# A change to a kernel

A Trainium2 kernel in raw Bass. Each change is traced through the code before it is run; then its result is given, and at the end why.

## The inputs

From the reference program:

~~~python
D_MODEL = 1024
BATCH = 1
SEQ = 1024
DEPTH = 1
DEC_BATCH = 1
DEC_SEQ = 64
PAST_LEN = 512
CHUNK = 64
Q_BLOCK = 128
N_MEM = 256
EPS = 1e-6
BRANCH_W = D_MODEL // 2
N_BRANCH = 3
SB_HEADS = 8
SB_DIM = BRANCH_W // SB_HEADS
SB_W = SB_HEADS * SB_DIM
GLA_HEADS = 4
GLA_DK = 64
GLA_DV = BRANCH_W // GLA_HEADS
GLA_K = GLA_HEADS * GLA_DK
GLA_V = GLA_HEADS * GLA_DV
GLA_RANK = 16
GLA_TAU = 16.0
MEM_HEADS = 4
MEM_DIM = BRANCH_W // MEM_HEADS
MEM_W = MEM_HEADS * MEM_DIM
SPLITS = (SB_W, SB_W, SB_W, GLA_K, GLA_K, GLA_V, GLA_RANK, GLA_V, MEM_W, N_BRANCH * D_MODEL)
IN_W = SB_W * 3 + GLA_K * 2 + GLA_V * 2 + GLA_RANK + MEM_W + N_BRANCH * D_MODEL
N_GROUPS = 4
EXPERTS_PER_GROUP = 8
N_EXPERTS = N_GROUPS * EXPERTS_PER_GROUP
TOP_K = 2
D_EXPERT = D_MODEL // 2
MOE_BLOCK = 128
kernel_name = 'hybrid_stream_sb_gla_hmoe_step'
~~~

The reference program's inputs, by name, type and shape:

~~~text
x_prompt: float32 [1, 1024, 1024]
x_sample: float32 [1, 64, 1024]
mem_prompt: float32 [1, 256, 1024]
cache_sb_k: float32 [1, 1, 512, 8, 64]
cache_sb_v: float32 [1, 1, 512, 8, 64]
state_gla: float32 [1, 1, 4, 64, 128]
cache_mem_k: float32 [1, 1, 256, 4, 128]
cache_mem_v: float32 [1, 1, 256, 4, 128]
norm_mix: float32 [1, 1024]
w_in: float32 [1, 1024, 6672]
w_gla_a2: float32 [1, 16, 256]
b_gla_a: float32 [1, 256]
gla_norm: float32 [1, 512]
norm_mem: float32 [1, 1024]
w_mem_kv: float32 [1, 1024, 1024]
w_branch: float32 [1, 3, 512, 1024]
w_out: float32 [1, 1024, 1024]
norm_ffn: float32 [1, 1024]
w_coarse: float32 [1, 1024, 4]
b_coarse: float32 [1, 4]
w_fine: float32 [1, 4, 1024, 8]
b_fine: float32 [1, 4, 8]
w_e_gate: float32 [1, 32, 1024, 512]
w_e_up: float32 [1, 32, 1024, 512]
w_e_down: float32 [1, 32, 512, 1024]
norm_final: float32 [1024]
~~~

## The kernel

This version passes the check below. Parts that the changes do not touch are left out, as marked.

~~~python
from contextlib import ExitStack
import concourse.bass as bass
from concourse import mybir
F32 = mybir.dt.float32
F32R = mybir.dt.float32r
BF16 = mybir.dt.bfloat16
I32 = mybir.dt.int32
U32 = mybir.dt.uint32
ACT = mybir.ActivationFunctionType
ALU = mybir.AluOpType
AX = mybir.AxisListType
P = 128
D = 1024
KC = D // P
SEQ, DEC = 1024, 64
T = SEQ + DEC
NT = 9
FULL = SEQ // P
GROUPS = [(0, 384), (384, 384), (768, 320)]
WIDE = [(0, 512), (512, 512), (1024, 64)]
PAST, NMEM, CH = 512, 256, 64
EPS = 1e-6
SBH, SBD = 8, 64
BW = 512
# ... lines 25 to 27 left out
RANK, TAU = 16, 16.0
# ... lines 29 to 33 left out
def rows_of(t):
    return P if t < FULL else DEC
# ... lines 36 to 47 left out
    for i, (wh, wl, xh, xl) in enumerate(parts):
        nc.tensor.matmul(out, wl, xh, start=(opens and i == 0), stop=False)
        nc.tensor.matmul(out, wh, xl, start=False, stop=False)
        last = nc.tensor.matmul(out, wh, xh, start=False, stop=(closes and i == len(parts) - 1))
    return last
def build(nc, io, stop_after=99):
# ... lines 54 to 58 left out
    htd = nc.dram_tensor("ffn_rows", (T, D), F32).ap()
    ysd = nc.dram_tensor("expert_rows", (SLOTS, D), F32).ap()
    slot_tok = nc.dram_tensor("slot_token", (SLOTS + 2 * P, 1), I32).ap()
    uid = [0]
    def at(name, shape, dt, off):
        uid[0] += 1
        return nc.alloc_sbuf_tensor_at(f"{name}_{uid[0]}", shape, dt, offset=BASE + off)
    BASE = 16512
    TW = T * 4
    XH, XL = 0, KC * TW
    OS = 2 * KC * TW
    OG, OM = OS + 4 * TW, OS + 8 * TW
    RING = OS + 12 * TW
    CON = RING + 9 * 4096
    R2 = CON + 4096
# ... lines 74 to 79 stand in the diff
    ident = at("ident", [P, P], F32, CON)
    below = at("below", [P, P], F32, CON + 512)
    above = at("above", [P, P], F32, CON + 1024)
    ones = at("ones", [P, P], F32, CON + 1536)
    stat = at("stat", [P, 64], F32, CON + 2048)
    nbias = at("nbias", [P, 64], F32, CON + 2304)
    glrT = at("glrT", [P, T], F32, R2)
    R3 = R2 + TW
    def sems(ctx, prefix, names):
        return [ctx.semaphore(f"{prefix}_{n}") for n in names.split()]
    HW = SBH // 2
    kTh = at("kTh", [P, HW, T], F32R, OG)
    kTl = at("kTl", [P, HW, T], F32R, OG + 4 * TW)
    vn = at("vn", [P, NT, BW], F32, OG + 8 * TW)
    Q0 = OG + 8 * TW + 18432
    qh = [at("qh", [P, T], F32R, Q0 + 2 * TW * i) for i in range(2)]
    ql = [at("ql", [P, T], F32R, Q0 + TW + 2 * TW * i) for i in range(2)]
    qbh = at("qbh", [P, P], F32R, R2 + 49152)
    qbl = at("qbl", [P, P], F32R, CON + 3360)
    assert Q0 + 4 * TW + 1024 <= CON
    whk = at("whk", [P, KC, BW], F32R, Q0)
    kn = at("kn", [P, BW], F32, Q0 + 16384)
    wrk = at("wrk", [P, KC, BW], F32, OS)
    wlk = at("wlk", [P, KC, BW], F32R, OS)
    gmix = at("gmix", [P, D], F32, R2)
    xn = at("xn", [P, D], F32, R2 + 4096)
    xt = at("xt", [P, D], F32, R2 + 8192)
    cks = at("cks", [P, 4, P], F32, R2)
    cvs = at("cvs", [P, 4, P], F32, R2 + 2048)
    ckTh = at("ckTh", [P, 512], F32R, R2 + 4096)
    ckTl = at("ckTl", [P, 512], F32R, R2 + 6144)
    wrq = at("wrq", [P, KC, P], F32, R2 + 8192)
    wlq = at("wlq", [P, KC, P], F32R, R2 + 8192)
    whq = at("whq", [P, KC, P], F32R, R2 + 12288)
    whv = at("whv", [P, KC, BW], F32R, R2 + 16384)
    wrv = at("wrv", [P, KC, BW], F32, R2 + 32768)
    wlv = at("wlv", [P, KC, BW], F32R, R2 + 32768)
    ATT0, SUF0 = R2 + 16384, R2 + 32768
    attT = [at("attT", [P, 512], F32, SUF0 + 10240 + 2048 * i) for i in range(3)]
    over = at("over", [P, T - DEC], BF16, SUF0 + 8192)
    assert SUF0 + 16384 <= R2 + 49152
    vsh = [at("vsh", [P, 3, BW], F32, Q0 + 2 * TW), at("vsh", [P, 6, BW], F32, OS + TW)]
    cvsh = at("cvsh", [P, 4, P], F32, SUF0 + 6144)
    vcol = at("vcol", [P, HW, NT], F32, CON + 3200)
# ... lines 124 to 130 stand in the diff
    ORDER = ["d", 7, 0, 6, 1, 5, 2, 4, 3]
    QSTEP = [[3, 5, 6]] + [[1, 3, 5]] * (HW - 1)
    CSTEP, SSTEP, LAG = 7, 8, 2
    NP = len(ORDER)
    rounds = [(hp, x) for hp in range(HW) for x in ORDER]
# ... lines 136 to 138 left out
    for t, (hp, x) in enumerate(rounds):
        first = fill[-1][-1] + 1 if fill else 0
        k = PAST + DEC if x == "d" else (x + 1) * P
# ... lines 142 to 155 left out
    for hp in range(HW):
        for i in range(NP):
            if i in QSTEP[hp]:
                events.append(("q", hp + 1, QSTEP[hp].index(i)))
            if i == CSTEP and hp + 1 < HW:
                events.append(("c", hp + 1, 0))
    nth = {e: i for i, e in enumerate(e for e in events if e[:2] != ("q", HW))}
    with ExitStack() as own, Stage(nc) as ctx:
        zz = [own.enter_context(nc.psum_tensor(f"scores{i}", [P, 1024], F32)) for i in range(2)]
        tb = own.enter_context(nc.psum_tensor("turned", [P, 1024], F32))
        mix = own.enter_context(nc.psum_tensor("mixed", [P, 1024], F32))
        half = lambda t, i: t[:, 512 * i:512 * i + 512]
        def extent(t, f):
            x, i = rounds[t][1], fill[t].index(f)
            if x == "d":
                return (DEC, P) if i else (P, 512)
            return P, 256 * min(2, x + 1 - 2 * i)
        OBK, PQ = half(mix, 0), half(mix, 1)
# ... lines 174 to 182 stand in the diff
            ctx, "q", "wq_in ck_in cv_in qwh qwl qprod ckturned pahigh palow glrd qbuilt")
        scored, sdone, scanned, tfilled, tcopied, used, ocopied, overlaid = sems(
            ctx, "sb", "scored sdone scanned tfilled tcopied used ocopied overlaid")
        early_in, late_in, last_in, vcol_in, vdiffed, lastdiffed, cvdiffed, vlast, vzeroed = sems(
# ... lines 187 to 197 left out
        def _(sp):
# ... lines 199 to 202 left out
            def weights(dst, c0, sem):
                for c in range(4):
                    sp.dma_start(dst[:, 2 * c:2 * c + 2, :], w_in_k[:, 2 * c:2 * c + 2, c0:c0 + BW]).then_inc(sem[c], 16)
            def column(x):
                row = vout[x * P + P - 1:x * P + P, :] if x < FULL else vouts[DEC - 1:DEC, :]
                sp.wait_ge(vstored, 16 * x + 16) if x < FULL else sp.wait_ge(vlast, 16)
# ... lines 209 to 215 left out
            def shift(dst, j0, j1, sem):
                sp.dma_start(dst[1:113, :, :], vn[0:112, j0:j1, :]).then_inc(sem, 16)
                sp.dma_start(dst[113:P, :, :], vn[112:P - 1, j0:j1, :]).then_inc(sem, 16)
                i0 = max(j0, 1)
                sp.dma_start(dst[0:1, i0 - j0:, :], vn[P - 1:P, i0 - 1:j1 - 1, :]).then_inc(sem, 16)
# ... lines 221 to 225 left out
            for t in range(NT):
# ... lines 227 to 229 left out
                if t + 2 == NT:
                    sp.wait_ge(normed, NT)
                    sp.dma_start(wrq[:, :, :], w_in_k[:, :, C_SQ:C_SQ + P]).then_inc(wq_in, 16)
# ... lines 233 to 236 left out
                sp.wait_ge(kcopied, t + 1)
                sp.dma_start(kout[t * P:t * P + P, :] if t < FULL else kouts[:, :], kn[0:r, :]).then_inc(kstored, 16)
# ... lines 239 to 241 left out
                sp.wait_ge(vcopied, t + 1)
                sp.dma_start(vout[t * P:t * P + P, :] if t < FULL else vouts[:, :],
                             vn[0:r, t, :]).then_inc(vstored if t < FULL else vlast, 16)
            last = vsh[1][:, 5, :]
            sp.dma_start(last[1:49, :], vn[0:48, FULL, :]).then_inc(last_in, 16)
            sp.dma_start(last[49:DEC, :], vn[48:DEC - 1, FULL, :]).then_inc(last_in, 16)
            sp.dma_start(last[0:1, :], cvf[PAST - 1:PAST, :]).then_inc(last_in, 16)
            cache_load(0)
            def q_load(b):
                c0 = C_SQ + b * P if b < HW else C_LR if b == HW else C_GQ
                sp.wait_ge(qprod, 3 * b)
                sp.dma_start(wrq[:, :, :], w_in_k[:, :, c0:c0 + P]).then_inc(wq_in, 16)
            q_load(1)
            column(FULL)
            for hp in range(HW - 1):
                sp.wait_ge(used, fill[NP * hp][-1] + 1)
                sp.dma_start(cks[:, :, :], ckd[:, :, (hp + 1) * P:(hp + 2) * P]).then_inc(ck_in, 16)
                sp.dma_start(cvs[:, :, :], cvd[:, :, (hp + 1) * P:(hp + 2) * P]).then_inc(cv_in, 16)
                cache_load(hp + 1)
                q_load(hp + 2)
            sp.wait_ge(kstored, 16 * NT)
# ... lines 263 to 269 stand in the diff
            q_load(HW + 1)
        @block.gpsimd
        def _(pool):
            nc.gpsimd.memset(ones[:, :], 1.0)
            nc.gpsimd.memset(ident[:, :], 0.0)
# ... lines 275 to 282 left out
            pool.sem_inc(const, 1)
            def cache_differ(hp):
                pool.wait_ge(cv_in, 64 * hp + 64)
                nc.gpsimd.tensor_tensor(cvs[:, :, :], cvsh[:, :, :], cvs[:, :, :], ALU.subtract).then_inc(cvdiffed, 1)
            pool.wait_ge(masks, 1)
            for q in (qbh, qbl):
                for u in range(2):
                    pool.drain()
                    last = nc.gpsimd.tensor_copy(q[64 * u:64 * u + 64, 64 - 64 * u:128 - 64 * u],
                                                 nbias[64 * u:64 * u + 64, :])
            last.then_inc(qbuilt, 1)
            pool.wait_ge(kcopied, NT)
            pool.drain()
            nc.gpsimd.memset(vsh[0][0:1, 0, :], 0.0).then_inc(vzeroed, 1)
            pool.wait_ge(vprod, NT)
            nc.gpsimd.memset(over[:, 0:T - DEC - P], 0.0)
            nc.gpsimd.memset(cvsh[0:1, 0, :], 0.0)
            pool.drain()
            nc.gpsimd.affine_select(out=over[:, T - DEC - P:T - DEC], in_=ones[:, :], compare_op=ALU.is_ge, fill=0.0,
                                    base=0, pattern=[[1, P]], channel_multiplier=-1)
            pool.drain()
            pool.sem_inc(overlaid, 1)
            pool.wait_ge(vlast, 16)
            pool.wait_ge(last_in, 48)
            nc.gpsimd.tensor_tensor(vn[0:DEC, FULL, :], shifted(FULL)[0:DEC, :], vn[0:DEC, FULL, :],
                                    ALU.subtract).then_inc(lastdiffed, 1)
            for hp in range(HW):
                cache_differ(hp)
        @block.tensor
        def _(pe):
            def turn_x(t):
                r = rows_of(t)
                pe.wait_ge(normed, t + 1)
                for q in range(2):
                    if t:
                        pe.wait_ge(xlow, 2 * t - 1 + q)
                    for k in range(4):
                        kk = 4 * q + k
                        last = nc.tensor.transpose(half(zz[0], q)[:, k * P:k * P + r],
                                                   xn[0:r, kk * P:(kk + 1) * P], ident[0:r, 0:r])
                    last.then_inc(xturned, 1)
            def keep(count):
# ... lines 325 to 337 stand in the diff
                last.then_inc(prod, 1)
            def turn_k(t):
                r = rows_of(t)
                pe.wait_ge(kcopied, t + 1)
                if t:
                    pe.wait_ge(klow, t)
                for hp in range(HW):
                    last = nc.tensor.transpose(OBK[:, hp * P:hp * P + r], kn[0:r, hp * P:(hp + 1) * P], ident[0:r, 0:r])
                last.then_inc(kturned, 1)
# ... lines 347 to 349 left out
                    pe.wait_ge(palow, nth[events[i - 1]] + 1)
                elif i:
                    pe.wait_ge(glrd, events[i - 1][2] + 1)
            def query(b, g):
# ... lines 354 to 359 stand in the diff
                pe.wait_ge(ck_in, 16 * hp + 16)
                if hp:
                    free_pq(("c", hp, 0))
                else:
                    pe.wait_ge(vcopied, FULL)
# ... lines 365 to 396 left out
            def turn(t, f):
                hp, x = rounds[t]
                bank = half(tb, f % 2)
# ... lines 400 to 403 left out
                if x == "d":
                    src = sfx[unit[t][0]]
# ... lines 406 to 416 left out
            def average(t, f):
                hp, x = rounds[t]
                i = fill[t].index(f)
                src = attT[f % 3]
# ... lines 421 to 429 left out
                for j in range(2 * i, min(2 * i + 2, x + 1)) if x != "d" else (range(4) if i == 0 else [4]):
                    for u in range(2):
                        U = slice(64 * u, 64 * u + 64)
                        V = slice(hp * P + 64 * u, hp * P + 64 * u + 64)
# ... lines 434 to 439 left out
                        else:
                            last = nc.tensor.matmul(OBK[U, 0:DEC], vn[0:DEC, FULL, V], src[0:DEC, U],
# ... lines 442 to 450 left out
            keep(6)
            K = lambda t: natural(t, whk, wlk, kwl, half(zz[1], t % 2), kcopied, kprod)
            V = lambda t: natural(t, whv, wlv, vwl, half(tb, t % 2), vcopied, vprod)
            for t in range(NT):
                K(t)
                if t + 1 < NT:
                    turn_x(t + 1)
                else:
                    query(0, 2)
                    turn_cache(0)
                V(t)
                turn_k(t)
            query(0, 0)
            pe.wait_ge(masks, 1)
            pe.wait_ge(klow, NT)
            pe.wait_ge(vcopied, NT)
            for t in range(NR + LAG):
                hp, i = t // NP, t % NP
# ... lines 469 to 490 left out
        def _(act):
# ... lines 492 to 502 left out
            def x_high(t):
                r = rows_of(t)
                for q in range(2):
                    act.wait_ge(xturned, 2 * t + q + 1)
                    nc.scalar.activation(xhi[:, 4 * q:4 * q + 4, t * P:t * P + r], bycol(half(zz[0], q))[:, :, 0:r],
                                         ACT.Copy).then_inc(xhigh, 1)
            def w_high(dst, src, sem, c, done):
                act.wait_ge(sem[c], 16)
                nc.scalar.activation(dst[:, 2 * c:2 * c + 2, :], src[:, 2 * c:2 * c + 2, :], ACT.Copy).then_inc(done, 1)
            def k_copy(t):
                act.wait_ge(kprod, t + 1)
                if t:
# ... lines 515 to 521 stand in the diff
                nc.scalar.activation(kTh[:, :, t * P:t * P + r], bycol(OBK)[:, :, 0:r], ACT.Copy).then_inc(khigh, 1)
            def q_split(b):
                act.wait_ge(wq_in, 16 * b + 16)
                if b:
                    act.wait_ge(qprod, 3 * b)
                nc.scalar.activation(whq[:, :, :], wrq[:, :, :], ACT.Copy).then_inc(qwh, 1)
            def q_high(b, g):
                c0, n = GROUPS[g]
                act.wait_ge(qprod, 3 * b + place_in_block(b, g) + 1)
                if b < HW:
                    if b == 1:
                        act.wait_ge(vdiffed, FULL)
                    last = nc.scalar.activation(qh[b % 2][:, c0:c0 + n], PQ[:, 0:n], ACT.Copy, scale=SBD ** -0.5)
                    if g == 2:
                        if b:
                            act.wait_ge(scored, unit[NP * (b - 1)][-1] + 1)
                        for u in range(2):
                            R = slice(64 * u, 64 * u + 64)
                            last = nc.scalar.activation(qbh[R, R], PQ[R, SEQ - c0:n], ACT.Copy, scale=SBD ** -0.5)
                    last.then_inc(pahigh, 1)
                else:
                    nc.scalar.activation(glrT[:, c0:c0 + n], PQ[:, 0:n], ACT.Copy).then_inc(glrd, 1)
            def c_high(hp):
                act.wait_ge(ckturned, hp + 1)
                nc.scalar.activation(ckTh[:, :], ckbank(hp), ACT.Copy).then_inc(pahigh, 1)
            def view(n, ap):
                return ap.rearrange("p (b c) -> p b c", b=2) if keys[n] > 576 else ap
            def scores_of(n):
                z, k = zz[lane(n)], keys[n]
                return z[:, :].rearrange("p (b c) -> p b c", b=2)[:, :, 0:k // 2] if k > 576 else z[:, 0:k]
            def rest(t):
                for n in unit[t]:
# ... lines 554 to 557 left out
            def evacuate(t, f):
# ... lines 559 to 562 left out
                nc.scalar.activation(attT[f % 3][0:r, 0:w], half(tb, f % 2)[0:r, 0:w], ACT.Copy).then_inc(tcopied, 1)
# ... lines 564 to 610 left out
        def _(ve):
# ... lines 612 to 622 left out
            def x_low(t):
                r = rows_of(t)
                for q in range(2):
                    ve.wait_ge(xhigh, 2 * t + q + 1)
                    nc.vector.tensor_tensor(xlo[:, 4 * q:4 * q + 4, t * P:t * P + r], bycol(half(zz[0], q))[:, :, 0:r],
                                            xhi[:, 4 * q:4 * q + 4, t * P:t * P + r].bitcast(F32),
                                            ALU.subtract).then_inc(xlow, 1)
            def w_low(dst, src, hi, c, high, done):
                ve.wait_ge(high, c + 1)
                nc.vector.tensor_tensor(dst[:, 2 * c:2 * c + 2, :], src[:, 2 * c:2 * c + 2, :],
                                        hi[:, 2 * c:2 * c + 2, :].bitcast(F32), ALU.subtract).then_inc(done, 1)
# ... lines 634 to 640 stand in the diff
                    ve.wait_ge(vstored, 16 * FULL)
                    ve.wait_ge(early_in, 48)
                elif j == 2:
                    ve.wait_ge(late_in, 48)
                nc.vector.tensor_tensor(vn[:, j, :], shifted(j), vn[:, j, :], ALU.subtract).then_inc(vdiffed, 1)
            def k_low(t):
                r = rows_of(t)
                ve.wait_ge(khigh, t + 1)
                nc.vector.tensor_tensor(kTl[:, :, t * P:t * P + r], bycol(OBK)[:, :, 0:r],
# ... lines 650 to 655 stand in the diff
                if b < HW:
                    ve.wait_ge(pahigh, nth["q", b, g] + 1)
                    last = nc.vector.scalar_tensor_tensor(out=ql[b % 2][:, c0:c0 + n], in0=PQ[:, 0:n], scalar=SBD ** -0.5,
                                                          in1=qh[b % 2][:, c0:c0 + n].bitcast(F32), op0=ALU.mult,
                                                          op1=ALU.subtract)
                    if g == 2:
                        for u in range(2):
                            R = slice(64 * u, 64 * u + 64)
                            last = nc.vector.scalar_tensor_tensor(out=qbl[R, R], in0=PQ[R, SEQ - c0:n], scalar=SBD ** -0.5,
                                                                  in1=qbh[R, R].bitcast(F32), op0=ALU.mult,
                                                                  op1=ALU.subtract)
                    last.then_inc(palow, 1)
            def c_low(hp):
                ve.wait_ge(pahigh, nth["c", hp, 0] + 1)
                nc.vector.tensor_tensor(ckTl[:, :], ckbank(hp), ckTh[:, :].bitcast(F32), ALU.subtract).then_inc(palow, 1)
# ... lines 671 to 680 left out
            def collect(t):
# ... lines 682 to 687 left out
                nc.vector.tensor_scalar(o_sb[:, hp, c0:c0 + w], OBK[:, 0:w], vcol[:, hp, j:j + 1], None, ALU.add).then_inc(ocopied, 1)
# ... lines 689 to 692 left out
            nc.vector.tensor_copy(identb[:, :], ident[:, :]).then_inc(masks, 1)
# ... lines 694 to 705 left out
            for t in range(NT):
                if t + 1 < NT:
                    x_low(t + 1)
                if t + 2 < NT:
# ... lines 710 to 715 stand in the diff
                k_low(t)
                if t + 2 == NT:
                    q_split(0)
            for j in range(4):
                differ(j)
            q_low(0, 0)
            differ(4)
# ... lines 723 to 784 left out
    G, E = [la, bs], [tt, qr]
# ... lines 786 to 793 left out
    with ExitStack() as own, Stage(nc) as ctx:
        pj2, qk, ub, ob = [own.enter_context(nc.psum_tensor(n, [P, 1024], F32)) for n in ("gproj", "gpair", "gupd", "gout")]
        QB = [qk[:, 0:512], qk[:, 512:1024], ub[:, 0:512], ub[:, 512:1024], qk[:, 0:512]]
        TB, VB = ob[:, 0:512], [ob[:, 512:1024], qk[:, 512:1024], ub[:, 0:512]]
        half = lambda t, i: t[:, 512 * i:512 * i + 512]
        both = lambda t: t[:, :].rearrange("p (h c) -> p h c", h=2)
        ctx.held += [w2_in, biases, gains]
        consts, g_in0, g_in1, g_in2, g_high, g_low, projected, drained, ranked, shifted, ln_done, scanned, grown, \
            qd_ready, kd_ready, ke_ready, turned, copied, paired, masked, updated, advanced, attended, squared, summed, logd, \
            rooted, normed, siged, siled, stored, st_in = sems(
# ... lines 804 to 806 left out
        row0, row1, mgain_in, msquared, mrooted, mnormed, mturned, mhigh, mlow, cache_in, scored, peaked, expd, scaled, \
            tturned, tcopied, outed, out_read, mstored = sems(
# ... lines 809 to 820 left out
        rbanks = [half(qk, 0), half(qk, 1), half(ub, 0)]
# ... lines 822 to 876 left out
        def _(pool):
            nc.gpsimd.memset(keep[:, :], 1.0)
            nc.gpsimd.tensor_tensor(osq[:, 0, 0:P], above[:, :], ident[:, :], ALU.add)
# ... lines 880 to 886 left out
            pool.drain()
            nc.gpsimd.tensor_copy(cmask[:, :], osq[:, 0, 0:P])
            pool.drain()
            pool.sem_inc(consts, 1)
# ... lines 891 to 901 stand in the diff
                memory = BLOCKS[b][0] in ("mk", "mv")
                c0, n = (0, NMEM) if memory else GROUPS[g]
                wh, wl = (ghi[b % 2], glo[b % 3]) if b else (whq, wlq)
                if b:
# ... lines 906 to 910 left out
                high = (lambda k: mhi[k // 4][:, k % 4, :]) if memory else (lambda k: xhi[:, k, c0:c0 + n])
                low = (lambda k: mlo[k // 4][:, k % 4, :]) if memory else (lambda k: xlo[:, k, c0:c0 + n])
                last = three_pass(nc, half(pj2, j % 2)[:, 0:n], [
                    (wh[:, k, :], wl[:, k, :], high(k), low(k)) for k in range(k0, k1)], k0 == 0, k1 == KC)
                if k1 == KC:
                    last.then_inc(projected, 1)
            def turn(p, kind, g):
# ... lines 918 to 928 left out
                src = ke if kind == "k" else vT[(3 * (2 * p + "ab".index(kind)) + g) % 4]
# ... lines 930 to 935 left out
            def pair(p, t):
# ... lines 937 to 1007 left out
            def memory_head(h):
# ... lines 1009 to 1024 left out
                def weigh(g):
                    c0, n = WIDE[g]
                    pe.wait_ge(tcopied, 7 * h + [4, 6, 7][g])
                    src = mn if g < 2 else cm
# ... lines 1029 to 1118 left out
        def _(act):
            nc.scalar.preload_act_table_set("natural_log_exp_and_others")
            def w_high(b):
                act.wait_ge(g_in[b % 3], 16 * ((b - 1) // 3) + 16)
                nc.scalar.activation(ghi[b % 2][:, :, :], graw[b % 3][:, :, :], ACT.Copy).then_inc(g_high, 1)
            def drain(j):
                b, g = units[j]
                kind, i = BLOCKS[b]
                c0, n = (0, NMEM) if kind in ("mk", "mv") else GROUPS[g]
                act.wait_ge(projected, j + 1)
                scale = 1.0
                if kind == "q":
                    if i:
                        act.wait_ge(qd_ready, 1)
                    dst, scale = qr[:, c0:c0 + n], CH ** -0.5
                elif kind == "k":
                    if i:
                        act.wait_ge(turned, 3)
                    dst = ke[:, c0:c0 + n]
                elif kind == "v":
                    vi = 3 * i + g
                    if vi >= 4:
                        act.wait_ge(turned, [3, 12][(vi - 4) // 6] + (vi - 4) % 6 + 1)
                    dst = vT[vi % 4][:, 0:n]
                elif kind == "mq":
                    dst, scale = mqT[:, c0:c0 + n], P ** -0.5
                    act.wait_ge(mnormed, 2)
                elif kind in ("mk", "mv"):
                    dst = (mkT if kind == "mk" else mvT)[:, :]
                elif kind == "gate":
                    dst = sg[g][:, 0:n]
                else:
                    if i < 2:
                        act.wait_ge(qd_ready, 2)
                        act.wait_ge(ke_ready, 2)
                    else:
                        act.wait_ge(siled, i - 1)
                    dst = G[i % 2][:, c0:c0 + n]
                nc.scalar.activation(dst, half(pj2, j % 2)[:, 0:n], ACT.Copy, scale=scale).then_inc(drained, 1)
# ... lines 1158 to 1212 left out
            def memory_high(t):
                for q in range(2):
                    act.wait_ge(mturned, 2 * t + q + 1)
                    nc.scalar.activation(mhi[q][:, :, t * P:(t + 1) * P], fours(QB[2 * t + q]), ACT.Copy).then_inc(mhigh, 1)
            def memory_head(h):
# ... lines 1218 to 1235 left out
                for g, (c0, n) in enumerate(WIDE):
                    act.wait_ge(outed, 3 * h + g + 1)
                    nc.scalar.activation(o_mem[:, h, c0:c0 + n], VB[g][:, 0:n], ACT.Copy).then_inc(out_read, 1)
# ... lines 1239 to 1279 left out
        def _(ve):
            nc.vector.memset(stat[:, 10:11], EPS)
            ve.drain()
            def w_low(b):
                ve.wait_ge(g_high, b)
                nc.vector.tensor_tensor(glo[b % 3][:, :, :], graw[b % 3][:, :, :], ghi[b % 2][:, :, :].bitcast(F32),
                                        ALU.subtract).then_inc(g_low, 1)
# ... lines 1287 to 1291 left out
            def scan(p):
# ... lines 1293 to 1298 left out
                nc.vector.tensor_tensor(blk(la[:, :]), blk(bs[:, :])[:, :, CH - 1:CH].to_broadcast([P, NCH, CH]),
                                        blk(bs[:, :]), ALU.subtract).then_inc(scanned, 1)
# ... lines 1301 to 1314 left out
            def copy(p, kind, g):
# ... lines 1316 to 1321 left out
                dst, src = ken if kind == "k" else gvn, half(ub, e % 2)
# ... lines 1323 to 1334 left out
            def advance(p, t):
# ... lines 1336 to 1340 left out
                for u in range(rows_of(t) // CH):
                    c = 2 * t + u
                    src, dst = (c, c + 1) if c < 16 else (17, 18)
                    ve.drain()
                    nc.vector.scalar_tensor_tensor(out=S[:, dst, :], in0=S[:, src, :], scalar=dec[:, p, c:c + 1],
                                                   in1=half(ub, u)[:, 0:P], op0=ALU.mult, op1=ALU.add).then_inc(advanced, 1)
# ... lines 1347 to 1354 left out
            def silu(h):
# ... lines 1356 to 1361 left out
                ve.sem_inc(siled, 1)
# ... lines 1363 to 1395 left out
            def memory_low(t):
                for q in range(2):
                    ve.wait_ge(mhigh, 2 * t + q + 1)
                    nc.vector.tensor_tensor(mlo[q][:, :, t * P:(t + 1) * P], fours(QB[2 * t + q]),
                                            mhi[q][:, :, t * P:(t + 1) * P].bitcast(F32), ALU.subtract).then_inc(mlow, 1)
            def memory_head(h):
# ... lines 1402 to 1416 left out
                def turn(q):
                    ve.wait_ge(tturned, 7 * h + 3 + q)
                    n = 2 * P if q < 4 else DEC
                    src = TB.rearrange("p (m c) -> p m c", m=2)[:, :, 0:n]
                    nc.vector.tensor_copy(pT[:, :, 2 * q * P:2 * q * P + n], src).then_inc(tcopied, 1)
# ... lines 1422 to 1561 left out
    pair = at("pair", [P, NT, 2], F32, f + 3168)
# ... lines 1563 to 1567 left out
    which = [at("which", [P, 2, P], F32, OS + 49152 + 1024 * i) for i in range(2)]
# ... lines 1569 to 1575 left out
    RAW, HI = 8, 6
# ... lines 1577 to 1629 left out
    with Stage(nc) as ctx:
        g_in0, g_in1, b_in0, b_in1, g_high, g_low, b_high, b_low, o_high, o_low, projected, gated, branched, weighed, \
            merged, cleared = sems(ctx, "mx", "g_in0 g_in1 b_in0 b_in1 g_high g_low b_high b_low o_high o_low projected "
                                   "gated branched weighed merged cleared")
        wo_in = sems(ctx, "wo", "0 1 2 3 4 5 6 7")
        router_in, gain_in, wo_high, wo_low, x0, x1, thigh, tlow, mixed, hdone, sq_done, rooted, ndone, hturned, ncopied, \
            logged, picked, ranked, taken, placed, listed, filled, consts, kept0, kept1, expd, counted, found, again, halved, offset, gained, lastcopied, asked = sems(
# ... lines 1637 to 1639 left out
        named, f0, f1, xturned, xhigh, xlow, used, high, lowed, silued, multiplied, gturned, hhigh, hlow, emptied, s0, s1, lefthalf, halfout, \
            *loaded = sems(ctx, "x", "named f0 f1 xturned xhigh xlow used high lowed silued multiplied gturned hhigh hlow "
                           "emptied s0 s1 lefthalf halfout " + " ".join(f"l{i}" for i in range(RAW)))
        more_t, more_in, more_g, more_u, more_d, more_turned, more_copied, more_hidden, more_silued, more_mult, more_hturned, \
            more_hcopied, more_down, more_read, more_out, passed = sems(
                ctx, "o", "t in g u d turned copied hidden silued mult hturned hcopied down read out passed")
        norm_in, diagonal, summed, added, inverted, finished, returned, closed, written, part_sum, part_square, eps_added = sems(
# ... lines 1647 to 1677 left out
        def _(sp):
# ... lines 1679 to 1714 left out
            def body(b, e):
                sp.wait_ge(more_down, b + 1)
                sp.sem_inc(passed, 1)
# ... lines 1718 to 1733 left out
        def _(pool):
# ... lines 1735 to 1745 left out
            for b in range(OVER):
                pool.wait_ge(branched, 3 * b + 3)
                dst = ysd[b * P + NE * P:b * P + NE * P + P, :].rearrange("p (a c) -> p a c", c=256)
                pool.dma_start(dst, nil[:, :].unsqueeze(1).to_broadcast([P, D // 256, 256])).then_inc(cleared, 16)
# ... lines 1750 to 1766 left out
            pool.sem_inc(consts, 1)
# ... lines 1768 to 1776 left out
            for n in range(NE):
# ... lines 1778 to 1781 left out
                if n == 0:
                    pool.sem_inc(asked, 1)
# ... lines 1784 to 1795 left out
            def body(b, e):
                pool.wait_ge(more_down, b + 1)
                pool.sem_inc(passed, 1)
                pool.dma_start(tcur[:, :], slot_tok[bass.ds(b * P + NE * P, P), :]).then_inc(more_t, 16)
                pool.wait_ge(more_t, 16 * b + 16)
                pool.sem_inc(passed, 1)
# ... lines 1802 to 1815 left out
        def _(pe):
# ... lines 1817 to 1836 left out
            def project(n, half, k0, k1):
# ... lines 1838 to 1847 left out
                for k in range(k0, k1):
                    if n == 0 and half == 0:
                        pe.wait_ge(wo_low, k + 1)
                    if n == FULL:
                        pair, out = tile_h[u][:, k, 0:2 * DEC], hbanks[u][half][:, :]
# ... lines 1853 to 1947 left out
            def turn_x(n):
                pe.wait_ge(fetched[n % 2], 16 * (n // 2) + 16)
                for q in range(2):
                    if n:
                        pe.wait_ge(xlow, 2 * n - 1 + q)
# ... lines 1953 to 1957 left out
            def up(n, kind, bank):
                if n:
                    pe.wait_ge(silued if kind == "g" else multiplied, n)
                for h in range(2):
                    q = place[kind, n, h]
                    pe.wait_ge(xlow, 2 * n + 1 + h)
                    pe.wait_ge(lowed, q + 1)
                    wh, wl = fours(hig[q % HI]), fours(low[q % RAW])
# ... lines 1966 to 1979 left out
            def down(n, h0=0, h1=2):
# ... lines 1981 to 1983 left out
                for h in range(h0, h1):
                    q = place["d", n, h]
                    pe.wait_ge(lowed, q + 1)
                    wh, wl = twos(hig[q % HI]), twos(low[q % RAW])
                    for c in range(2):
                        bank, cols = ([Z0, Z1] if n < NE - 1 else [PA, PB])[c], slice(c * 512, c * 512 + 512)
# ... lines 1990 to 2014 left out
            pe.sem_inc(more_down, 1)
# ... lines 2016 to 2043 left out
            pe.sem_inc(closed, 1)
# ... lines 2045 to 2058 left out
        def _(act):
            def w_high(i):
                u = i % 2
                act.wait_ge(g_in[u], 16 * (i // 2))
                nc.scalar.activation(ghi[u][:, :, :], graw[u][:, :, :], ACT.Copy).then_inc(g_high, 1)
            def wb_high(i):
                u = i % 2
                act.wait_ge(b_in[u], 16 * (i // 2) + 16)
                nc.scalar.activation(bhi[u][:, :, :], braw[u][:, :, :], ACT.Copy).then_inc(b_high, 1)
            def o_split(n):
                if n:
                    act.wait_ge(branched, 3 * KC * n)
                for c in range(4):
                    nc.scalar.activation(ohi[:, c, :], branch[n][:, c, :], ACT.Copy).then_inc(o_high, 1)
            def sigmoid(i):
                for g, (c0, m) in enumerate(GROUPS):
# ... lines 2075 to 2078 left out
                    src = gbanks[g] if i else sg[g]
                    nc.scalar.activation(gate_of(i, g)[:, 0:m], src[:, 0:m], ACT.Sigmoid).then_inc(gated, 1)
            def wo_split(k):
                act.wait_ge(wo_in[k], 16)
                nc.scalar.activation(woh[k][:, :], wor[k][:, :], ACT.Copy).then_inc(wo_high, 1)
            def tile_high(n):
# ... lines 2085 to 2090 left out
                nc.scalar.activation(tile_h[u][:, :, 0:rows], mixT[:, :, n * P:n * P + rows], ACT.Copy).then_inc(thigh, 1)
# ... lines 2092 to 2100 left out
            def half_square():
                act.wait_ge(hdone, 2 * FULL + 1)
                nc.scalar.activation(wide(xt[0][0:DEC, 0:512]), hlast[0:DEC, 0:4, :], ACT.Square, scale=D ** -0.5,
                                     accum_out=partial[0:DEC, :]).then_inc(halved, 1)
            def norm_last():
# ... lines 2106 to 2116 left out
                nc.scalar.activation(nrow[0][R, :], nrow[0][R, :], ACT.Copy, scale=rms[R, FULL:NT]).then_inc(ndone, 1)
            def n_copy(n):
                rows = rows_of(n)
                for q in range(2 if n < FULL else 1):
# ... lines 2121 to 2125 left out
                    nc.scalar.activation(nT[:, 4 * q:4 * q + 4, 0:rows],
                                         [A0, A1][q][:, :].rearrange("p (k t) -> p k t", k=4)[:, :, 0:rows],
                                         ACT.Copy).then_inc(ncopied, 1)
            def split_high(q):
# ... lines 2130 to 2138 left out
                nc.scalar.activation(hig[q % HI][:, :], raw[q % RAW][:, :], ACT.Copy).then_inc(high, 1)
# ... lines 2140 to 2188 left out
            def x_high(n):
                for q in range(2):
                    act.wait_ge(xturned, 2 * n + q + 1)
                    nc.scalar.activation(xeh[n % 2][:, 4 * q:4 * q + 4, :].rearrange("p a b -> p (a b)"),
                                         [A0, A1][q][:, :], ACT.Copy).then_inc(xhigh, 1)
# ... lines 2194 to 2198 left out
            def h_high(n):
                act.wait_ge(gturned, n + 1)
                nc.scalar.activation(hth[n % 2][:, :, :].rearrange("p a b -> p (a b)"), TB[:, :], ACT.Copy).then_inc(hhigh, 1)
# ... lines 2202 to 2210 left out
            def last_out():
# ... lines 2212 to 2214 left out
                nc.scalar.activation(ye[n % 2][:, 0:512], PA[:, :], ACT.Copy).then_inc(halfout, 1)
# ... lines 2216 to 2218 left out
                nc.scalar.activation(ye[n % 2][:, 512:D], PB[:, :], ACT.Copy).then_inc(emptied, 1)
# ... lines 2220 to 2289 left out
        def _(ve):
# ... lines 2291 to 2584 left out
            def add(t):
# ... lines 2586 to 2638 left out
    arrays, io = {}, {}
# ... lines 2640 to 2642 left out
        io[name] = nc.dram_tensor(f"in_{name}_dram", a.shape, _mybir.dt.from_np(a.dtype), kind="ExternalInput").ap()
# ... lines 2644 to 2648 left out
~~~

## The check

Each version is built for the chip and then run in the instruction-level simulator with its race detector on. The run must end, and the outputs must be finite and agree with the reference within bounds. A version can fail by a data race, a semaphore race, a deadlock, NaN or inf, wrong values, a read of memory that it has not written, or a refusal by the build. The simulator fills memory that was never written with NaN and refuses most reads of bytes that still belong to an earlier tile.

## Change 1, to the kernel above

~~~diff
--- before.py
+++ after.py
@@ -74,6 +74,7 @@
     END = 212800
     xhi = at("xhi", [P, KC, T], F32R, XH)
     xlo = at("xlo", [P, KC, T], F32R, XL)
+    xboth = at("xboth", [P, 2, KC, T], F32R, XH)
     o_sb = at("o_sb", [P, 4, T], F32, OS)
     o_gla = at("o_gla", [P, 4, T], F32, OG)
     o_mem = at("o_mem", [P, 4, T], F32, OM)
@@ -124,7 +125,7 @@
     shifted = lambda j: vsh[j // 3 > 0][:, j - 3 * (j // 3 > 0), :]
     neverd = at("neverd", [P, DEC], BF16, CON + 2816)
     identb = at("identb", [P, P], BF16, CON + 2944)
-    w2c = [at("w2c", [RANK, P], F32, CON - 1024 + 512 * p) for p in range(2)]
+    w2c = [at("w2c", [2 * RANK, P], F32, CON - 1024 + 512 * p) for p in range(2)]
     bat = at("bat", [P, 2], F32, R2 + 49664)
     gnt = at("gnt", [P, 4], F32, R2 + 49696)
     w2_in, biases, gains = [nc.alloc_semaphore(name=f"gl_{n}") for n in ("w2_in", "biases", "gains")]
@@ -174,9 +175,9 @@
         ckbank = lambda hp: PQ if hp else half(tb, 1)
         place_in_block = lambda b, g: [1, 2, 0][g] if b == 0 else g
         gain_in, x_in, const, squared, inverted, rooted, normed, xturned, xhigh, xlow, kwh, kwl, vwh, vwl, \
-            kprod, vprod, kcopied, vcopied, kturned, khigh, klow, kstored, vstored, masks = sems(
+            kprod, vprod, kcopied, vcopied, kturned, khigh, klow, kstored, vstored, masks, khalf = sems(
                 ctx, "kv", "gain_in x_in const squared inverted rooted normed xturned xhigh xlow kwh kwl vwh vwl kprod vprod "
-                "kcopied vcopied kturned khigh klow kstored vstored masks")
+                "kcopied vcopied kturned khigh klow kstored vstored masks khalf")
         wk_in = sems(ctx, "wk", "0 1 2 3")
         wv_in = sems(ctx, "wv", "0 1 2 3")
         wq_in, ck_in, cv_in, qwh, qwl, qprod, ckturned, pahigh, palow, glrd, qbuilt = sems(
@@ -263,7 +264,9 @@
             sp.wait_ge(vstored, 16 * FULL)
             sp.wait_ge(vlast, 16)
             for p in range(2):
-                sp.dma_start(w2c[p][:, :], io["w_gla_a2"][0, :, p * P:(p + 1) * P]).then_inc(w2_in, 16)
+                for u in range(2):
+                    sp.dma_start(w2c[p][u * RANK:(u + 1) * RANK, :],
+                                 io["w_gla_a2"][0, :, p * P:(p + 1) * P]).then_inc(w2_in, 16)
             with nc.allow_non_contiguous_dma(reason="a few hundred scalars, once"):
                 sp.dma_start(bat[:, :], io["b_gla_a"][0, :].rearrange("(h p) -> p h", p=P)).then_inc(biases, 16)
                 sp.dma_start(gnt[:, :], io["gla_norm"][0, :].rearrange("(h p) -> p h", p=P)).then_inc(gains, 16)
@@ -325,13 +328,18 @@
                 for _ in range(count):
                     nc.tensor.transpose(OBK[:, 0:P], ident[:, :], ident[:, :])
             def natural(t, wh, wl, split, bank, copied, prod):
-                c0 = min(t * P, T - P)
+                c0 = t * P
                 pe.wait_ge(xlow, 2 * t + 2)
                 if t >= 2:
                     pe.wait_ge(copied, t - 1)
                 for k in range(KC):
                     if t == 0 and k % 2 == 0:
                         pe.wait_ge(split, k // 2 + 1)
+                    if t == FULL:
+                        pair = xboth[:, :, k, c0:c0 + DEC]
+                        nc.tensor.matmul(bank, pair, wl[:, k, :], start=(k == 0), stop=False)
+                        last = nc.tensor.matmul(bank, pair, wh[:, k, :], start=False, stop=(k == KC - 1))
+                        continue
                     nc.tensor.matmul(bank, xhi[:, k, c0:c0 + P], wl[:, k, :], start=(k == 0), stop=False)
                     nc.tensor.matmul(bank, xlo[:, k, c0:c0 + P], wh[:, k, :], start=False, stop=False)
                     last = nc.tensor.matmul(bank, xhi[:, k, c0:c0 + P], wh[:, k, :], start=False, stop=(k == KC - 1))
@@ -354,6 +362,12 @@
                 c0, n = GROUPS[g]
                 pe.wait_ge(qwl, b + 1)
                 free_pq(("q", b, g))
+                if b == HW:
+                    for k in range(KC):
+                        nc.tensor.matmul(PQ[:, 0:n], whq[:, k, :], xlo[:, k, c0:c0 + n], start=(k == 0), stop=False)
+                        last = nc.tensor.matmul(PQ[:, 0:n], whq[:, k, :], xhi[:, k, c0:c0 + n], start=False, stop=(k == KC - 1))
+                    last.then_inc(qprod, 1)
+                    return
                 three_pass(nc, PQ[:, 0:n], [(whq[:, k, :], wlq[:, k, :], xhi[:, k, c0:c0 + n], xlo[:, k, c0:c0 + n])
                                             for k in range(KC)]).then_inc(qprod, 1)
             def turn_cache(hp):
@@ -515,7 +529,10 @@
                     act.wait_ge(kturned, t)
                     act.wait_ge(kstored, 16 * t)
                 src = half(zz[1], t % 2)
-                nc.scalar.activation(kn[0:rows_of(t), :], src if t < FULL else src[P - DEC:P, :], ACT.Copy).then_inc(kcopied, 1)
+                if t < FULL:
+                    nc.scalar.activation(kn[:, :], src, ACT.Copy).then_inc(kcopied, 1)
+                else:
+                    nc.scalar.activation(kn[0:DEC, :], src[0:DEC, :], ACT.Copy).then_inc(khalf, 1)
             def k_high(t):
                 r = rows_of(t)
                 act.wait_ge(kturned, t + 1)
@@ -634,7 +651,15 @@
             def v_copy(t):
                 ve.wait_ge(vprod, t + 1)
                 src = half(tb, t % 2)
-                nc.vector.tensor_copy(vn[0:rows_of(t), t, :], src if t < FULL else src[P - DEC:P, :]).then_inc(vcopied, 1)
+                if t < FULL:
+                    nc.vector.tensor_copy(vn[:, t, :], src).then_inc(vcopied, 1)
+                else:
+                    nc.vector.tensor_copy(vn[0:DEC, t, :], src[0:DEC, :])
+                    ve.drain()
+                    nc.vector.tensor_tensor(vn[0:DEC, t, :], vn[0:DEC, t, :], src[DEC:P, :], ALU.add).then_inc(vcopied, 1)
+            def k_add():
+                ve.wait_ge(khalf, 1)
+                nc.vector.tensor_tensor(kn[0:DEC, :], kn[0:DEC, :], half(zz[1], FULL % 2)[DEC:P, :], ALU.add).then_inc(kcopied, 1)
             def differ(j):
                 if j == 0:
                     ve.wait_ge(vzeroed, 1)
@@ -650,6 +675,10 @@
                                         kTh[:, :, t * P:t * P + r].bitcast(F32), ALU.subtract).then_inc(klow, 1)
             def q_split(b):
                 ve.wait_ge(qwh, b + 1)
+                if b == HW:
+                    nc.vector.tensor_tensor(whq[:, :, RANK:2 * RANK], wrq[:, :, 0:RANK], whq[:, :, 0:RANK].bitcast(F32),
+                                            ALU.subtract).then_inc(qwl, 1)
+                    return
                 nc.vector.tensor_tensor(wlq[:, :, :], wrq[:, :, :], whq[:, :, :].bitcast(F32), ALU.subtract).then_inc(qwl, 1)
             def q_low(b, g):
                 c0, n = GROUPS[g]
@@ -710,6 +739,7 @@
                     invert(t + 2)
                     norm(t + 2)
                 if t + 1 == NT:
+                    k_add()
                     q_low(0, 2)
                     c_low(0)
                 v_copy(t)
@@ -891,11 +921,11 @@
         @block.tensor
         def _(pe):
             def rank(p):
-                pe.wait_ge(w2_in, 32)
+                pe.wait_ge(w2_in, 64)
                 if p:
                     pe.wait_ge(shifted, p)
                 for g, (c0, n) in enumerate(WIDE):
-                    last = nc.tensor.matmul(rbanks[g][:, 0:n], w2c[p][:, :], glrT[0:RANK, c0:c0 + n], start=True, stop=True)
+                    last = nc.tensor.matmul(rbanks[g][:, 0:n], w2c[p][:, :], glrT[0:2 * RANK, c0:c0 + n], start=True, stop=True)
                 last.then_inc(ranked, 1)
             def unit(j, k0=0, k1=KC):
                 b, g = units[j]
~~~

### Trace

1. Hunks in order.
 - `xboth` `[P, 2, KC, T]` F32R at XH, aliasing `xhi` and `xlo`.
 - `w2c[p]` grows from 16 to 32 partitions, still 512 bytes each.
 - New semaphore `khalf`.
 - SP: four `w2c` DMAs on `w2_in`, not two.
 - PE `natural`: at t=8, two matmuls per k with a 2×64 stationary operand; `c0` becomes 1024.
 - PE `query`: at b=4, two passes with `whq` only, into PQ.
 - ACT `k_copy(8)`: copies `src[0:64]` to `kn`, increments `khalf`.
 - VE: `v_copy(8)` becomes copy, drain, add; new `k_add`; `q_split(4)` writes `whq` columns 16..31.
 - VE loop at t=8: `k_add` goes first.
 - `rank`: waits for 64 and contracts 32 rows.

2. `xboth` layout. XH=0 and XL=KC\*TW=8·4352=34816. The second dimension of `xboth` steps KC·T=8704 elements, which is 34816 bytes. So `xboth[:,0]` is exactly `xhi` and `xboth[:,1]` is `xlo`. The step is along the free dimension and stays inside the tensor, and 8704 is below the 16-bit step limit of 32768. Stationary columns are 2·64=128 and the output is a 128×512 fp32 bank. Both halves were written as F32R by ACT and VE under the other names. `pe.wait_ge(xlow, 2 * t + 2)` = 18 covers the last `x_low(8)`, which itself followed `xhigh`. The bytes are written before the read.

3. `natural(8)` arithmetic. k=0: `pair`·wl with start; then `pair`·wh adds. k=7 closes with stop. Output rows 0..63 hold xhi·(wl+wh), rows 64..127 hold xlo·(wl+wh). Is `last` still bound after `continue`? It is assigned in the branch, so `last.then_inc(prod, 1)` lands on k=7's second matmul. The sum of the row halves is the wanted product, with the low·low term added, so values only get closer.

4. K tile 8. ACT waits `kprod` 9, `kturned` 8, `kstored` 128, writes `kn[0:64]`, increments `khalf`. VE `k_add` waits `khalf` 1, reads `kn` and zz[1] bank 0 (8%2=0) partitions 64..127, writes `kn[0:64]`, increments `kcopied` to 9. Operands: one PSUM input, one SBUF input. The Trainium skill's VectorE page compares start quadrants only between two SBUF inputs for the hang, and the PSUM page permits one PSUM tensor input. Legal on both counts. In and out on `kn` are the same elements, in the same order.

5. Could two engines incrementing `kcopied` make a wait ambiguous? ACT makes increments 1..8. Its `k_copy(8)` waits `kturned` 8, and `turn_k(7)` waits `kcopied` 8, so all eight ACT increments have landed before `khalf`, which precedes the VE increment. Every value of `kcopied` has one possible source.

6. Readers after `kcopied` 9: the SP store of `kn`, `turn_k(8)`, and GpSimd's `vsh[0]` memset over `whk` bytes. K(8) finished before `kprod` 9, so the chain kprod, ACT, khalf, VE, kcopied orders the memset. zz[1] bank 0 is next written by scores; PE waits `klow` 9 first, and that follows `turn_k(8)`, hence `k_add`. ACT and VE reads of the bank are ordered by `khalf`, so no bank collision. While `k_add` runs, PE uses PQ (mix) and tb, which are other banks.

7. Deadlock check. `k_add` leads VE's iteration 8. It needs `k_copy(8)`, which needs K(8), which needs `x_low(8)`, issued by VE in iteration 7, and `turn_k(7)`, needing `klow` 7 and `kcopied` 8, both earlier. The ACT loop order is left out. If ACT did `q_high(0,2)` and `c_high(0)` first, those need `query(0,2)` (`qwl` 1, from `q_split(0)` in VE iteration 7) and `turn_cache(0)` (`vcopied` 8, given by `v_copy(7)`). Neither needs VE past `k_add`, so no cycle arises from either order.

8. `v_copy(8)`. VE copies `src[0:64]` to `vn[0:64, 8]`, then `ve.drain()`, then adds `src[64:128]`. The skill warns that a same-engine read-after-write needs more than program order; the explicit drain waits for the engine to go idle. Only the add increments `vcopied`, so SP's `vcopied` 9 and PE's wait see the finished sum. V(8) lies in tb bank 0, `turn_cache(0)` in tb bank 1.

9. Low-rank block, b=4. ACT writes all of `whq`, increments `qwh`; VE waits `qwh` 5 and writes `whq[:, :, 16:32]` = wrq[0:16] − whq[0:16]. Source and destination columns are disjoint. PE waits `qwl` 5. PQ rows 0..15 become Wh·x and rows 16..31 Wl·x, x being high plus low. Previously `wlq` overwrote `wrq` (same address R2+8192); now `wrq` stays unchanged. Can the next load overwrite `wrq` while VE reads? `q_load(5)` waits `qprod` 15, which needs all three groups of b=4, each after `qwl` 5. The new branch increments `qprod` once per group, so the count holds. `q_split(5)` takes the ordinary path and fills `whq` and `wlq` for the next stage.

10. `glrT`. ACT copies `PQ[:, 0:n]` over all 128 partitions, so rows 16..31 are written. Columns 0..1087 come from three groups: 384+384+320. `rank` reads `glrT[0:32]` with the duplicated `w2c`: A2ᵀ·(Wh·x) + A2ᵀ·(Wl·x), the correct sum. Matching partitions 0..31 on both operands.

11. `w2c` bytes. CON−1024 = RING+35840. `kn` is Q0+16384 = RING+34816 up to RING+36864, so `kn` overlaps `w2c`, now also on partitions 16..31. SP issues these DMAs after `kstored` 144, `vstored` and `vlast`, and after waits on `used` for later rounds, which follow `klow` 9 and therefore `turn_k(8)` and `k_add`. `ql[1]` ends at Q0+4·TW = RING+35840, just below. Four increments of 16 give 64, and `rank` waits 64, so both halves of both tiles have landed.

12. Semaphores: one more in a stage of several dozen, against the 256 on the core, of which some are reserved. No SBUF growth: both aliases lie in existing bytes.

13. Weighing: no value, order or legality fault is found. The riskiest new access is `k_add` on `kn` and zz[1], shared by ACT, VE, SP and PE; `ve.wait_ge(khalf, 1)` and the moved `kcopied` increment close it. Remaining doubt lies in the builder's acceptance of a two-dimensional stationary pattern and of VE inputs starting at partitions 0 and 64, and in lines left out. The forecast is a pass.

Verdict before the run: it passes the check (chance of passing: 86 in 100).

### Result

The version was refused by the build.

~~~text
AssertionError: matmul: the stationary operand (lhsT) lowers to [[17408, 128], [8704, 2], [1, 64]], which must be a [K, M] pattern with exactly one free dimension (got 3 dims including the partition dim); slice or rearrange lhsT so its free dims merge (the compiler back end: "RHS AP can only have one free dimension")
  line 314, in build: @block.tensor
  line 469, in _: K(t)
  line 466, in <lambda>: K = lambda t: natural(t, whk, wlk, kwl, half(zz[1], t % 2), kcopied, kprod)
  line 340, in natural: nc.tensor.matmul(bank, pair, wl[:, k, :], start=(k == 0), stop=False)
~~~

## Trying a fix

The message says the stationary operand of `natural` lowers to `[[17408, 128], [8704, 2], [1, 64]]`. The 17408 is the partition step of `xboth`, 8704 = KC·T separates the high and low halves, and 64 is `DEC`. The halves cannot merge into one run, so `pair = xboth[:, :, k, c0:c0 + DEC]` sets off the refusal; step 2 checked only addresses and sizes. A repair has to supply 128 adjacent columns per k, 4096 bytes in all. `xhi` and `xlo` must keep their layout for the queries. `xn` is exactly 4096 bytes, and `turn_x(8)` is its last printed reader. The next owner is `ckTh` and `ckTl`, filled after `turn_cache(0)`, so V(8) is placed before that call. No other printed matmul uses `xboth`.

~~~diff
--- before.py
+++ after.py
@@ -75,5 +75,5 @@
     xhi = at("xhi", [P, KC, T], F32R, XH)
     xlo = at("xlo", [P, KC, T], F32R, XL)
-    xboth = at("xboth", [P, 2, KC, T], F32R, XH)
+    xpair = at("xpair", [P, KC, 2 * DEC], F32R, R2 + 4096)
     o_sb = at("o_sb", [P, 4, T], F32, OS)
     o_gla = at("o_gla", [P, 4, T], F32, OG)
@@ -337,5 +337,5 @@
                         pe.wait_ge(split, k // 2 + 1)
                     if t == FULL:
-                        pair = xboth[:, :, k, c0:c0 + DEC]
+                        pair = xpair[:, k, :]
                         nc.tensor.matmul(bank, pair, wl[:, k, :], start=(k == 0), stop=False)
                         last = nc.tensor.matmul(bank, pair, wh[:, k, :], start=False, stop=(k == KC - 1))
@@ -472,6 +472,7 @@
                 else:
                     query(0, 2)
+                V(t)
+                if t + 1 == NT:
                     turn_cache(0)
-                V(t)
                 turn_k(t)
             query(0, 0)
@@ -519,4 +520,6 @@
                 for q in range(2):
                     act.wait_ge(xturned, 2 * t + q + 1)
+                    if t == FULL:
+                        nc.scalar.activation(xpair[:, 4 * q:4 * q + 4, 0:DEC], bycol(half(zz[0], q))[:, :, 0:DEC], ACT.Copy)
                     nc.scalar.activation(xhi[:, 4 * q:4 * q + 4, t * P:t * P + r], bycol(half(zz[0], q))[:, :, 0:r],
                                          ACT.Copy).then_inc(xhigh, 1)
@@ -642,4 +645,7 @@
                 for q in range(2):
                     ve.wait_ge(xhigh, 2 * t + q + 1)
+                    if t == FULL:
+                        nc.vector.tensor_tensor(xpair[:, 4 * q:4 * q + 4, DEC:2 * DEC], bycol(half(zz[0], q))[:, :, 0:DEC],
+                                                xhi[:, 4 * q:4 * q + 4, t * P:t * P + r].bitcast(F32), ALU.subtract)
                     nc.vector.tensor_tensor(xlo[:, 4 * q:4 * q + 4, t * P:t * P + r], bycol(half(zz[0], q))[:, :, 0:r],
                                             xhi[:, 4 * q:4 * q + 4, t * P:t * P + r].bitcast(F32),
~~~

`xpair[:, k, :]` is one run of 128 columns. Each half of four k fills the 2048 bytes of `xn` whose transposes `xturned` has counted, and `xlow` 18 covers every write before K(8). V(8) now finishes before `ckturned` 1 lets `c_high(0)` overwrite the pair; it needs only `vcopied` 7, so no cycle appears. The risks are an unprinted use of `xn`, and a later fault in the added sums that the refusal hid. A pass is more likely. Chance of passing: 83 in 100.

The patched version passed the check.

The pass confirms that the build takes the packed 128 columns and that the summed halves agree with the reference; the patched version was not run on a chip. It cures the fault and keeps the change's two-matmul form. It moves `turn_cache(0)`, and with it `c_high(0)` and `c_low(0)`, behind V(8), and adds two packing instructions each on ACT and VE. The forecast's "it needs only `vcopied` 7" is false: `natural` also waits for `xlow` 18, which K(8) has already waited for, so the conclusion that no cycle appears stands. The sentence that a repair has to supply 128 adjacent columns is stricter than the message, which asks for one free dimension. Step 2 also checked more than addresses and sizes: it followed the `xlow` wait.

## Why change 1 failed

The deciding rule comes from the message: a stationary operand must be a [K, M] pattern with a single free dimension. Two free dimensions with counts above 1, as here, merge into one only where the outer step equals the inner step times its count. Before the change `natural` passed slices such as `xhi[:, k, c0:c0 + P]`, each already one unit-step run.

The build refuses the version of change 1, so no program exists for it and nothing reaches a chip.

The trace in hindsight. Step 2 went wrong. It said "The step is along the free dimension and stays inside the tensor, and 8704 is below the 16-bit step limit of 32768", then "Stationary columns are 2·64=128". It tested the addresses and the size of the step and counted the columns, but it did not ask whether the two runs merge. It had both figures and did not compare them.

The printed code held a hint: a later stage takes its pair as `tile_h[u][:, k, 0:2 * DEC]`, one run of 128 columns; how its second half is filled is not printed.

Step 13 named "the builder's acceptance of a two-dimensional stationary pattern" as a doubt, yet left it unresolved and forecast a pass. Another doubt that it named, VE inputs that start at partitions 0 and 64, proved harmless under the check: the patched version keeps `k_add` and the add in `v_copy(8)`, and it passes.

To carry over. When a change gives a matmul a new stationary operand, for instance two separated buffers joined through an aliased view, write out its step and count pairs. Outside `perf_mode=DoubleRow`, the free dimensions must merge into one, which for dimensions with counts above 1, as here, needs the outer step to equal the inner step times its count.
